# A change to a kernel

A Trainium2 kernel in Tile. Each change is traced through the code before it is run; then its result is given, and at the end why.

## The inputs

From the reference program:

~~~python
D_MODEL = 1024
BATCH = 1
SEQ = 2048
DEPTH = 1
CTX_LEN = 256
GRID_W = 64
D_MIX = 2 * D_MODEL
W_BR = D_MIX // 4
NORM_EPS = 1e-6
HY_ORDER = 2
HY_EMB = 33
HY_BANDS = (HY_EMB - 1) // 2
HY_HID = 64
HY_SHORT = 3
HY_TARGET = 1e-2
HY_MIN_DECAY = math.log(HY_TARGET) / 1.5
HY_MAX_DECAY = math.log(HY_TARGET) / 0.3
HY_EPS = 1e-6
RG_HEADS = 8
RG_HD = W_BR // RG_HEADS
RG_C = 8.0
RG_CONV = 4
HG_DK = 128
HG_HEADS = W_BR // HG_DK
HG_CHUNK = 64
M2_HD = 64
M2_HEADS = W_BR // M2_HD
M2_GROUPS = 2
M2_STATE = 128
M2_CONV = 4
M2_CHUNK = 64
M2_XBC = W_BR + 2 * M2_GROUPS * M2_STATE
PIECES = (3 * W_BR, W_BR, W_BR, W_BR, W_BR, W_BR, W_BR, W_BR, W_BR, M2_XBC, M2_HEADS, W_BR)
IN_COLS = sum(PIECES)
SPLIT_IDX = tuple(int(v) for v in np.cumsum(PIECES)[:-1])
kernel_name = 'hybrid_hyena_rglru_hgrn2_ssd_prefix'
_first_inputs = setup_inputs
_narrow_inputs = setup_inputs
~~~

The reference program's inputs, by name, type and shape:

~~~text
x: float32 [1, 2048, 1024]
c: float32 [1, 1024]
ctx: float32 [1, 256, 1024]
c_ctx: float32 [1024]
w_mod: float32 [1, 1024, 3072]
b_mod: float32 [1, 3072]
norm_w: float32 [1, 1024]
w_in: float32 [1, 1024, 7176]
w_out: float32 [1, 2048, 1024]
hy_conv_w: float32 [1, 3, 1536]
hy_conv_b: float32 [1, 1536]
hy_w1: float32 [1, 33, 64]
hy_b1: float32 [1, 64]
hy_w2: float32 [1, 64, 64]
hy_b2: float32 [1, 64]
hy_w3: float32 [1, 64, 2048]
hy_freq: float32 [1, 64]
hy_skip: float32 [1, 2, 512]
rg_conv_w: float32 [1, 2, 4, 512]
rg_conv_b: float32 [1, 2, 512]
rg_wa: float32 [1, 2, 8, 64, 64]
rg_ba: float32 [1, 2, 512]
rg_wx: float32 [1, 2, 8, 64, 64]
rg_bx: float32 [1, 2, 512]
rg_lam: float32 [1, 2, 512]
hg_lb: float32 [1, 2, 512]
hg_norm_w: float32 [1, 512]
m2_conv_w: float32 [1, 2, 4, 1024]
m2_conv_b: float32 [1, 2, 1024]
m2_dt_bias: float32 [1, 2, 8]
m2_a_log: float32 [1, 2, 8]
m2_d: float32 [1, 2, 8]
m2_norm_w: float32 [1, 512]
final_norm_w: float32 [1024]
~~~

## The kernel

This version passes the check below. Parts that the changes do not touch are left out, as marked.

~~~python
import math
from contextlib import ExitStack
from itertools import chain
import numpy as np
import concourse.bass as bass
import concourse.tile as tile
from concourse import mybir
from concourse._compat import with_exitstack
F32 = mybir.dt.float32
F32R = mybir.dt.float32r
I32 = mybir.dt.int32
BF16 = mybir.dt.bfloat16
AF = mybir.ActivationFunctionType
ALU = mybir.AluOpType
AX = mybir.AxisListType
PSUM = bass.MemoryType.PSUM
DRAM = bass.MemoryType.DRAM
D = 1024
KD = D // 128
NL = 2048
NC = 256
NT = NC + NL
W = 512
CH = 128
EPS = 1e-6
C_HY, C_GHY, C_RG, C_GRG, C_Q, C_FF, C_FB, C_V, C_GHG, C_XBC, C_DT, C_GM2 = (
    0, 1536, 2048, 2560, 3072, 3584, 4096, 4608, 5120, 5632, 6656, 6664)
def _layout():
    rows = {}
    n = 0
    for name, r in (
        ("c", 8), ("c_ctx", 8), ("b_mod", 24), ("norm_w", 8),
        ("hy_conv_w", 36), ("hy_conv_b", 12),
        ("rg_conv_w", 32), ("rg_conv_b", 8), ("rg_ba", 8), ("rg_bx", 8), ("rg_lam", 8),
        ("m2_conv_w", 64), ("m2_conv_b", 16), ("hg_lb", 8), ("hy_skip", 8),
    ):
        rows[name] = (n, r)
        n += r
    return rows, n
PROWS, NPROWS = _layout()
NPT = (NPROWS + 127) // 128
def host_constants():
    f = np.float32
    n = NL
    t = np.linspace(0.0, 1.0, n, dtype=f)[:, None]
    bands = np.linspace(1e-4, 15, 16, dtype=f)[None]
    ang = f(2.0 * math.pi / n) * np.arange(n, dtype=f)[:, None] * bands
    emb = np.concatenate([t, np.cos(ang), -np.sin(ang)], axis=-1).T
    zt = np.zeros((2, 64, n // 2))
    zt[:, :33] = emb.reshape(33, 2, n // 2).transpose(1, 0, 2)
    lo, hi = math.log(1e-2) / 1.5, math.log(1e-2) / 0.3
    deltas = np.abs(np.linspace(lo, hi, W, dtype=f))
    win = np.exp(-t * deltas).T
    win = np.concatenate([win, np.zeros((W, 1))], axis=1)
    n2 = np.arange(128)[:, None, None]
    k1 = np.arange(17)[None, :, None]
    k2 = np.arange(128)[None, None, :]
    ph = 2.0 * math.pi * ((n2 * (k1 + 32 * k2)) % 4096) / 4096.0
    ec, es = np.cos(ph), np.sin(ph)
    ef = np.stack([ec, es, -es], axis=2)
    eg = np.stack([ec, es - ec, -es - ec], axis=2)
    for k in (0, 16):
        eg[:, k] = np.stack([0.0 * ec[:, k], ec[:, k], -es[:, k]], axis=1)
    wk = np.where((np.arange(17) == 0) | (np.arange(17) == 16), 1.0, 2.0)[None, :, None] / 4096.0
    ict, ist = np.transpose(ec, (2, 1, 0)) * wk, np.transpose(es, (2, 1, 0)) * wk
    ei = np.stack([ict, ist, -ist], axis=2)
    d1 = np.zeros((8, 16, 32, 8))
    dk = np.zeros((4, 32, 32, 4))
    d2 = np.zeros((32, 4, 4, 16))
    n1 = np.arange(16)
    for j in range(32):
# ... lines 72 to 83 left out
    gt = (s[:, None] > s[None, :])
    lvl = np.zeros((2, 4, 32, 6, 32))
    u = np.arange(32)
    lvl[:, :, :, 0, :] = np.eye(32)
# ... lines 88 to 94 left out
    return {
        "k_zt": g(zt.reshape(128, n // 2)), "k_win": g(win),
        "k_ef": g(ef), "k_eg": g(eg), "k_ei": g(ei),
        "k_d1": g(d1.reshape(128, 256)), "k_d2": g(d2.reshape(128, 64)),
        "k_dk": g(dk.reshape(128, 128)),
        "k_tri": g(np.stack([ident, le, gt, le.T, gt.T], axis=1)),
        "k_t64": g(np.stack([le & near, gt & near, le.T & near, gt.T & near], axis=1)),
        "k_lvl": g(lvl.reshape(2, 128, 6 * 32).transpose(1, 0, 2)),
    }
def weave(*streams, stop=False):
    live = [[g, 0.0, total] for g, total in streams]
    while live:
        s = min(live, key=lambda t: t[1] / t[2])
        cost = next(s[0], None)
        if cost is not None:
            s[1] += max(cost, 1e-3)
            continue
        if stop and s[0] is streams[0][0]:
            return
        live.remove(s)
# ... lines 115 to 128 left out
def pipelined(streams):
    live = []
    for s in chain(streams, [None] * 8):
        live = ([s] if s is not None else []) + live
        kept = []
        for g in live:
            c = next(g, None)
            if c is not None:
                kept.append(g)
                yield c
        live = kept
def run(*streams):
    for g in streams:
        for _ in g:
            pass
class Kern:
    def __init__(self, ctx, tc, a):
        self.ctx, self.tc, self.nc, self.a = ctx, tc, tc.nc, a
        self.const = self.pool(ctx, "const")
        self.mid = None
        self.dr = ctx.enter_context(tc.tile_pool(name="dr", bufs=1, space=DRAM))
        self.pmap, self.turn, self.ready = {}, {}, {}
        self.silu = True
        self.evac = self.nc.scalar.copy
    def pool(self, e, name, bufs=1, side="left"):
        return e.enter_context(self.tc.tile_pool(name=name, bufs=bufs, side=side, reuse_waits="tile"))
    def banks(self, e, name, side, tags, more=False, **names):
        p = e.enter_context(self.tc.tile_pool(name=name, bufs=1, space=PSUM, side=side, reuse_waits="tile"))
        for n, t in chain(((t, t) for t in tags), names.items()):
            old = self.pmap.get(n, [])
            self.pmap[n] = [(p, t, tags[t])] * tags[t] + (old if more else [])
            if more:
                e.callback(self.pmap.__setitem__, n, old)
    def pst(self, name):
        slots = self.pmap[name]
        self.turn[name] = i = self.turn.get(name, -1) + 1
        p, tag, n = slots[i % len(slots)]
        return p.tile([128, 512], F32, tag=tag, name=name, bufs=n)
    def dt(self, name, shape):
        return self.dr.tile(list(shape), F32, tag=name, name=name)
    def mm(self, out, lhsT, rhs, start, stop):
        self.nc.tensor.matmul(out=out, lhsT=lhsT, rhs=rhs, start=start, stop=stop)
    def mm3(self, out, l, r, first, last):
        (lh, ll), (rh, rl) = l, r
        self.mm(out, lh, rh, first, False)
        self.mm(out, lh, rl, False, False)
        self.mm(out, ll, rh, False, last)
    def tr(self, out, in_):
        self.nc.tensor.transpose(out=out, in_=in_, identity=self.ident)
    def params(self):
        nc, a, const = self.nc, self.a, self.const
        tri = const.tile([128, 5, 128], F32, name="tri")
        nc.sync.dma_start(out=tri, in_=a["k_tri"])
        self.ident = tri[:, 0, :]
        self.tri = tri
        lvl = self.mid.tile([128, 2, 6, 32], F32, name="lvl")
        nc.sync.dma_start(out=lvl, in_=a["k_lvl"].rearrange("p d (l t) -> p d l t", l=6))
        self.lvl = lvl
        ones = const.tile([128, 128], F32, name="ones")
        nc.vector.memset(ones, 1.0)
        self.ones = ones
        cols = const.tile([128, NPT * 128], F32, name="cols")
        with ExitStack() as e:
            p = self.pool(e, "prm")
            for i in range(NPT):
                r = min(128, NPROWS - i * 128)
                t = p.tile([128, 128], F32, name=f"prow{i}")
                nc.sync.dma_start(out=t[:r], in_=a["params"][i * 128:i * 128 + r])
                q = self.pst("prt")
                nc.tensor.transpose(out=q[:, :r], in_=t[:r], identity=self.ident[:r, :r])
                nc.scalar.copy(out=cols[:, i * 128:i * 128 + r], in_=q[:, :r])
        self.cols = cols
        self.epsb = const.tile([128, 1], F32, name="epsb")
        nc.vector.memset(self.epsb, EPS)
    def col(self, name, i=0, n=None):
        o, r = PROWS[name]
        return self.cols[:, o + i:o + i + (n or 1)]
    def bcast_rows(self, dst, src, n):
        for o in range(0, n, 512):
            m = min(512, n - o)
            q = self.pst("bc")
            self.mm(q[:, :m], self.ones[0:1, :], src[0:1, o:o + m], True, True)
            self.nc.scalar.copy(out=dst[:, o:o + m], in_=q[:, :m])
    def rstd(self, out, ss, inv_n, pool, w, tag):
        nc = self.nc
        v = pool.tile([128, w], F32, tag=f"{tag}v", name=f"{tag}v")
        r = pool.tile([128, w], F32, tag=f"{tag}r", name=f"{tag}r")
        t = pool.tile([128, w], F32, tag=f"{tag}t", name=f"{tag}t")
        nc.vector.tensor_scalar(out=v, in0=ss, scalar1=inv_n, scalar2=EPS, op0=ALU.mult, op1=ALU.add)
        nc.scalar.activation(out=r, in_=v, func=AF.Sqrt)
        nc.vector.reciprocal(out=r, in_=r)
        nc.vector.tensor_tensor(out=t, in0=r, in1=r, op=ALU.mult)
        nc.vector.tensor_tensor(out=t, in0=t, in1=v, op=ALU.mult)
        nc.vector.tensor_scalar(out=t, in0=t, scalar1=-0.5, scalar2=1.5, op0=ALU.mult, op1=ALU.add)
        nc.vector.tensor_tensor(out=out, in0=r, in1=t, op=ALU.mult)
    def modulation(self, p):
        nc, a, const = self.nc, self.a, self.const
        self.sc = const.tile([128, 8, 2], F32, name="sc")
        self.sh = const.tile([128, 8, 2], F32, name="sh")
        self.gb = const.tile([128, D], F32, name="gb")
        cond = p.tile([128, 8, 32], F32, name="cond")
        nc.vector.memset(cond, 0.0)
        o, _ = PROWS["c"]
        sg = p.tile([128, 16], F32, name="csg")
        nc.scalar.activation(out=sg, in_=self.cols[:, o:o + 16], func=AF.Silu)
        nc.vector.tensor_copy(out=cond[:, :, 0:2], in_=sg.rearrange("p (s k) -> p k s", s=2))
        brow = p.tile([1, D], F32, name="brow")
        nc.sync.dma_start(out=brow, in_=a["b_mod"][0:1, 2 * D:3 * D])
        cols = p.tile([128, 32], F32, name="mcol")
        self.sel = p.tile([128, 1], F32, name="msel")
        nc.vector.tensor_reduce(
            out=self.sel, in_=self.ident.rearrange("p (k s) -> p k s", s=32)[:, :, 0:1].rearrange("p k s -> p (k s)"),
            op=ALU.add, axis=AX.X)
        for j in range(24):
            wt = p.tile([128, 8, 128], F32, tag="wm", name="wm", bufs=4)
# ... lines 244 to 248 left out
            r = p.tile([128, 128], F32, tag="mrow", name="mrow", bufs=2)
            nc.scalar.copy(out=r, in_=q[:, :128])
            if j < 16:
                t = q[:, 128:256]
                self.tr(t, r)
                tv = t.rearrange("p (k s) -> p s k", s=32)[:, 0:2]
                nc.vector.tensor_reduce(out=cols[:, 2 * j:2 * j + 2], in_=tv, op=ALU.add, axis=AX.X)
            else:
                c = slice((j - 16) * 128, (j - 15) * 128)
# ... lines 258 to 270 left out
    def h_tiles(self, n, pool, name):
        return [pool.tile([128, 8, n], F32R, tag=f"{w}{n}", name=f"{w}{name}", bufs=1) for w in ("hi", "lo")]
    def load_h(self, h, src, t0, n, s, xp):
        nc = self.nc
        hi, lo = h
        for u in range(0, n, 256):
            xt = [xp.tile([128, D], F32, tag="x", name="x", bufs=4) for i in range(2)]
            ss = xp.tile([128, 4], F32, tag="ss", name="ss", bufs=2)
            rs = xp.tile([128, 2], F32, tag="rs", name="rs", bufs=2)
            for i in range(2):
                nc.sync.dma_start(out=xt[i], in_=src[t0 + u + i * 128:t0 + u + (i + 1) * 128, :])
                for c in range(2):
                    sq = xp.tile([128, 2, 256], F32, tag="h", name="sq", bufs=2)
# ... lines 284 to 291 left out
            for k in range(0, 8, 2):
                q = self.pst("xT")
                t = xp.tile([128, 2, 256], F32, tag="h", name="h", bufs=2)
# ... lines 295 to 303 left out
                eng.tensor_tensor(
                    out=lo[:, k:k + 2, u:u + 256], in0=t, in1=hi[:, k:k + 2, u:u + 256], op=ALU.subtract)
                yield 0.44
    def spill(self):
        d = self.dt
        self.HY = [d(f"HY{i}", [W, NL]) for i in range(3)]
        self.G1 = d("G1", [128, 4, NL])
        self.U2 = d("U2", [128, 4, NT])
        self.G3 = d("G3", [128, 4, NL])
        self.Q = d("Q", [128, 4, NT])
        self.Z = [d("ZF", [128, 4, NT]), d("ZB", [128, 4, NT])]
        self.V = d("V", [NT, W])
        self.G8 = d("G8", [NL, W])
        self.X9 = d("X9", [128, 8, NT])
        self.DT = d("DT", [NT, 8])
        self.G11 = d("G11", [NL, W])
    def weights(self, c0, n, wp):
        nc = self.nc
        if c0 in self.ready:
            return self.ready.pop(c0)
        raw = wp.tile([128, 8, 260], F32, tag="wraw", name="wraw", bufs=1)
        nc.sync.dma_start(
            out=raw[:, :, :n], in_=self.a["w_in"][0, :, c0:c0 + n].rearrange("(k p) c -> p k c", p=128))
        hi = wp.tile([128, 8, 260], F32R, tag="whi", name="whi")
        lo = wp.tile([128, 8, 260], F32R, tag="wlo", name="wlo")
        self.evac(out=hi[:, :, :n], in_=raw[:, :, :n])
        nc.gpsimd.tensor_tensor(out=lo[:, :, :n], in0=raw[:, :, :n], in1=hi[:, :, :n], op=ALU.subtract)
        return hi, lo
    def gate(self, out, q):
        nc = self.nc
        if self.silu:
            nc.scalar.activation(out=out, in_=q, func=AF.Silu)
            return
        nc.scalar.activation(out=out, in_=q, func=AF.Sigmoid)
        nc.vector.tensor_tensor(out=out, in0=out, in1=q, op=ALU.mult)
    def conv_cm(self, c0, j):
        nc = self.nc
        def emit(w, block):
            (hi, lo), u0, n = block
            wh, wl = w
            t0 = u0 - NC
            first, last = t0 == 0, t0 + n == NL
            for r in (j, j + 1):
                q = self.pst("pq")
# ... lines 348 to 352 left out
                u = self.yp.tile([128, n + 4], F32, tag="hu", name="hu")
# ... lines 354 to 363 left out
                y = self.yp.tile([128, n + 4], F32, tag="hv", name="hv")[:, a:b]
                cw = lambda t: self.hcw[:, t, r:r + 1]
                nc.scalar.activation(out=y, in_=u[:, a + 1:b + 1], func=AF.Identity, scale=cw(1), bias=cw(3))
                for t in (0, 2):
# ... lines 368 to 371 left out
                    z = self.yp.tile([128, n + 4], F32, tag="hz", name="hz")[:, a:b]
# ... lines 373 to 375 left out
                if r >= 8:
                    g = self.yp.tile([128, n + 4], F32, tag="hg", name="hg")[:, a:b]
# ... lines 378 to 382 left out
    def cm(self, c0, j, dst, ep, gate=False, ctx=True, base=0):
        nc = self.nc
        def emit(w, block):
            (hi, lo), u0, n = block
            wh, wl = w
            for e in range(2):
# ... lines 389 to 394 left out
                st = ep.tile([128, 512], F32, tag="st", name="st")
# ... lines 396 to 403 left out
        def emit(w, block):
            (hi, lo), u0, nt = block
            wh, wl = w
            for i in range(nt // 128):
                q = self.pst("pt")
                t = slice(i * 128, (i + 1) * 128)
                for k in range(8):
                    self.mm3(q[:, :n], (hi[:, k, t], lo[:, k, t]), (wh[:, k, :n], wl[:, k, :n]), k == 0, k == 7)
                    if k < 7:
                        yield 0.33
                put(u0 + i * 128, q)
                yield 0.33
# ... lines 416 to 442 left out
    def cost(tasks, blocks):
        return sum(10.4 * b[2] / 512 for t in tasks for b in blocks if t[2] or b[1] >= NC)
    def columns(self, ep):
        nc = self.nc
        def put_v(o):
            def f(u, q):
                st = ep.tile([128, 260], F32, tag="sv", name="sv")
                self.evac(out=st[:, :256], in_=q[:, :256])
                nc.sync.dma_start(out=self.V[u:u + 128, o:o + 256], in_=st[:, :256])
            return f
        def put_gate(dst, wrow, o):
            def f(u, q):
                st = ep.tile([128, 260], F32, tag="sv", name="sv")
                self.gate(st[:, :256], q[:, :256])
                nc.gpsimd.tensor_tensor(out=st[:, :256], in0=st[:, :256], in1=wrow[:, o:o + 256], op=ALU.mult)
                nc.sync.dma_start(out=dst[u - NC:u - NC + 128, o:o + 256], in_=st[:, :256])
            return f
        def put_dg(u, q):
            st = ep.tile([128, 260], F32, tag="sv", name="sv")
            nc.scalar.copy(out=st[:, 0:8], in_=q[:, 0:8])
            nc.sync.dma_start(out=self.DT[u:u + 128, :], in_=st[:, 0:8])
            if u >= NC:
                self.gate(st[:, 8:260], q[:, 8:260])
                nc.sync.dma_start(out=self.G11[u - NC:u - NC + 128, 0:252], in_=st[:, 8:260])
        def put_g2(u, q):
            st = ep.tile([128, 260], F32, tag="sv", name="sv")
            self.gate(st, q[:, :260])
            nc.sync.dma_start(out=self.G11[u - NC:u - NC + 128, 252:512], in_=st)
# ... lines 471 to 484 left out
    def row(self, t, ap, name):
        n = t.shape[1]
        with ExitStack() as e_:
            p = self.pool(e_, f"row{name}")
            r = p.tile([1, n], F32, name=f"r{name}")
            self.nc.sync.dma_start(out=r, in_=ap)
            self.bcast_rows(t, r, n)
    def hy_mlp(self, hold, window):
        nc, a, tc = self.nc, self.a, self.tc
        self.hs = [hold.tile([128, NL], F32R, name=f"hs{i}") for i in range(2)]
        self.w3h = hold.tile([128, 4 * W], F32R, name="w3h")
        self.w3l = hold.tile([64, 4 * W], F32R, name="w3l")
        with ExitStack() as e_:
            p = self.pool(e_, "fl", side="right")
            zt = p.tile([128, NL // 2], F32, name="zt")
            nc.sync.dma_start(out=zt, in_=a["k_zt"])
            ws = p.tile([128, 259], F32, name="mlp")
            nc.sync.dma_start(out=ws, in_=a["mlp"])
            w1, w2, bf = ws[:, 0:128], ws[:, 128:256], ws[:, 256:259]
            w3 = p.tile([128, 4 * W], F32, name="w3")
            for e in range(2):
                nc.sync.dma_start(out=w3[e * 64:(e + 1) * 64, :], in_=a["hy_w3"][0])
            window(0)
            nc.gpsimd.tensor_copy(out=self.w3h, in_=w3)
            fb = p.tile([128, 2], F32, name="fb")
            nc.vector.tensor_scalar(out=fb, in0=bf[:, 0:2], scalar1=bf[:, 2:3], scalar2=None, op0=ALU.mult)
            nc.gpsimd.tensor_tensor(out=self.w3l, in0=w3[:64], in1=self.w3h[:64], op=ALU.subtract)
            h = p.tile([128, NL // 2], F32, name="h1")
            for layer in range(2):
                for b in range(2):
                    s = slice(b * 512, (b + 1) * 512)
                    q = self.pst("fq")
                    self.mm(q, *((w2, h[:, s]) if layer else (w1, zt[:, s])), True, True)
                    x = p.tile([128, 512], F32, tag="fx", name="fx", bufs=2)
                    kk = p.tile([128, 512], F32, tag="fk", name="fk", bufs=2)
                    nc.scalar.activation(
                        out=x, in_=q, func=AF.Identity, scale=bf[:, 2:3], bias=fb[:, layer:layer + 1])
                    if layer == 0:
                        self.sin(h[:, s], x, kk)
                        continue
                    o = x
                    self.sin(o, x, kk)
                    hi = p.tile([128, 512], F32R, tag="fh", name="fh", bufs=2)
                    lo = p.tile([128, 512], F32R, tag="fg", name="fg", bufs=2)
                    nc.scalar.copy(out=hi, in_=o)
                    nc.vector.tensor_tensor(out=lo, in0=o, in1=hi, op=ALU.subtract)
                    for e in range(2):
                        r = slice(e * 64, (e + 1) * 64)
                        c = slice(e * 1024 + b * 512, e * 1024 + (b + 1) * 512)
                        nc.scalar.copy(out=self.hs[0][0:64, c], in_=hi[r])
                        nc.vector.tensor_copy(out=self.hs[0][64:128, c], in_=lo[r])
            nc.gpsimd.tensor_copy(out=self.hs[1][:, 0:1], in_=self.hs[0][:, 0:1])
            nc.gpsimd.tensor_copy(out=self.hs[1][:, 1:1024], in_=self.hs[0][:, NL - 1:1024:-1])
            nc.vector.tensor_copy(out=self.hs[1][:, 1024:], in_=self.hs[0][:, 1024:0:-1])
    def hy_taps(self, z, win, o, ct):
        nc = self.nc
        ab = z.tile([128, 8], F32, tag="ab", name="ab", bufs=2)
        i = o * 4 + ct
        for n, (d, b) in enumerate(((0, 1), (1, 0), (1, 1), (0, 0))):
            t = z.tile([128, 1024], F32, tag="taps", name="taps", bufs=3)
            c0 = o * 2 * W + d * W + ct * 128
            for e in range(2):
                r = slice(b * 1024 + e * 512, b * 1024 + (e + 1) * 512)
                q = self.pst("fq")
                self.mm(q, self.w3h[:, c0:c0 + 128], self.hs[d][:, r], True, False)
                self.mm(q, self.w3l[:, c0:c0 + 128], self.hs[d][:64, r], False, True)
                w = win[:, NL - r.start:NL - r.stop:-1] if d else win[:, r]
                nc.vector.tensor_tensor(out=t[:, e * 512:(e + 1) * 512], in0=q, in1=w, op=ALU.mult)
                yield 0.86
            j = z.tile([128, 1024], BF16, tag="fj", name="fj", bufs=1)
            nc.scalar.activation(out=j, in_=t, func=AF.Abs, accum_out=ab[:, n:n + 1])
            if n == 3:
                nc.vector.tensor_reduce(out=ab[:, 4:5], in_=ab[:, 0:4], op=ALU.add, axis=AX.X)
                nc.vector.tensor_scalar(out=ab[:, 5:6], in0=ab[:, 4:5], scalar1=1e-6, scalar2=None, op0=ALU.add)
                nc.vector.reciprocal(out=self.hnr[:, i:i + 1], in_=ab[:, 5:6])
                nc.vector.scalar_tensor_tensor(
                    out=t[:, 0:1], in0=ab[:, 5:6], scalar=self.col("hy_skip", i), in1=t[:, 0:1],
                    op0=ALU.mult, op1=ALU.add)
            nc.sync.dma_start(out=self.KT[o][ct][:, d * NL + b * 1024:d * NL + (b + 1) * 1024], in_=t)
        yield 0.0
    def conv_setup(self):
        nc = self.nc
        nc.vector.tensor_copy(out=self.hcw[:, 0:3], in_=self.col("hy_conv_w", 0, 36).rearrange("p (t j) -> p t j", t=3))
        nc.vector.tensor_copy(out=self.hcw[:, 3], in_=self.col("hy_conv_b", 0, 12))
        nc.vector.tensor_tensor(
            out=self.hcw[:, :, 4:12], in0=self.hcw[:, :, 4:12],
            in1=self.hnr.unsqueeze(1).to_broadcast([128, 4, 8]), op=ALU.mult)
    def hy_load(self, z, u, i):
        if u < 8:
            src = self.KT[u % 2][u // 2].rearrange("(g c) (m n) -> (c m) g n", c=4, m=32)
            self.zz[u, i] = z.tile([128, 16, 128], F32, tag="zz", name="zz", bufs=3)
            self.nc.sync.dma_start(out=self.zz[u, i], in_=src[:, i * 16:i * 16 + 16])
    def hy_spectrum(self, z, eg, dk, u):
        nc = self.nc
        o, cq = u % 2, u // 2
        A = z.tile([128, 32, 128], F32, tag="A", name="A", bufs=1)
        for g in range(0, 32, 4):
            if g % 16 == 0:
                self.hy_load(z, u + (g + 16) // 32, 1 - g // 16)
                zz = self.zz[u, g // 16]
            q = self.pst("f1")
            for i in range(4):
                self.mm(q[:, i * 128:(i + 1) * 128], zz[:, g % 16 + i, :], dk, True, True)
            out = A[:, :, g * 4:g * 4 + 16].rearrange("p j (g c) -> p g j c", c=4)
            in_ = q.rearrange("p (g j c) -> p g j c", g=4, j=32)
            if g % 8:
                nc.vector.tensor_copy(out=out, in_=in_)
            else:
                nc.scalar.copy(out=out, in_=in_)
            yield 0.87
        for k in (0, 16) + tuple(range(1, 16)):
            jr, ji = self.jj(k)
            if k % 3 == 1 and k < 16:
                S = z.tile([128, 3, 128], F32, tag="AS", name="AS", bufs=2)
                nc.gpsimd.tensor_tensor(
                    out=S, in0=A[:, 2 * k:2 * k + 5:2], in1=A[:, 2 * k + 1:2 * k + 6:2], op=ALU.add)
# ... lines 601 to 607 left out
            ks = z.tile([128, 2, 128], F32, tag="ks", name="ks", bufs=4)
            if ji is None:
                nc.scalar.copy(out=ks, in_=q3[:, 1:3])
            else:
                t = z.tile([128, 128], F32, tag="kt", name="kt", bufs=2)
# ... lines 613 to 618 left out
    def jj(k1):
        return (0, None) if k1 == 0 else (1, None) if k1 == 16 else (2 * k1, 2 * k1 + 1)
    def sin(self, out, x, k):
        nc = self.nc
        big = 1.5 * 2.0 ** 23
        c1 = 6.28125
        nc.vector.tensor_scalar(out=k, in0=x, scalar1=1.0 / (2 * math.pi), scalar2=big, op0=ALU.mult, op1=ALU.add)
        nc.vector.tensor_scalar(out=k, in0=k, scalar1=big, scalar2=None, op0=ALU.subtract)
        for c in (c1, 2 * math.pi - c1):
            nc.vector.scalar_tensor_tensor(out=x, in0=k, scalar=-c, in1=x, op0=ALU.mult, op1=ALU.add)
        pi = float(np.nextafter(np.float32(math.pi), np.float32(0)))
        nc.vector.tensor_scalar(out=x, in0=x, scalar1=pi, scalar2=-pi, op0=ALU.min, op1=ALU.max)
        nc.scalar.activation(out=out, in_=x, func=AF.Sin)
    def fft1(self, A, c0, zs, d1, eng):
        nc = self.nc
        q = self.pst("f1")
        for i, zt in enumerate(zs):
            self.mm(q[:, i * 256:(i + 1) * 256], zt, d1, True, True)
        n = len(zs)
        dst = A[:, :, c0:c0 + 8 * n].rearrange("p j (g c) -> p g j c", c=8)
        src = q[:, :n * 256].rearrange("p (g j c) -> p g j c", g=n, j=32)
        if eng:
            nc.vector.tensor_copy(out=dst, in_=src)
        else:
            nc.scalar.copy(out=dst, in_=src)
    def hy_fft(self, p, v, ea, pa):
        nc, a = self.nc, self.a
        self.BH = self.dt("BH", [W, NL])
        zview = lambda t, i: t[i * 32:(i + 1) * 32, :].rearrange("(g c) (m n) -> (c m) g n", c=8, m=16)
        d1 = p.tile([128, 256], F32, name="d1")
        nc.sync.dma_start(out=d1, in_=a["k_d1"])
        d2 = p.tile([128, 64], F32, name="d2")
        nc.sync.dma_start(out=d2, in_=a["k_d2"])
        for hf in range(2):
            A = pa.tile([128, 32, 256], F32, tag="A", name="A")
            B = p.tile([128, 64, 32, 4], F32, tag="B", name="B")
            for i in range(8):
                z = v.tile([128, 4, 128], F32, tag="z", name="z")
# ... lines 657 to 666 left out
    def hy_freq(self, hf, o, k1, v, A, B):
# ... lines 668 to 670 left out
        ks = v.tile([128, 2, 256], F32, tag="ks", name="ks")
        nc.sync.dma_start(out=ks, in_=self.KS[o][:, k1, :, ch])
        ef = v.tile([128, 3, 128], F32, tag="ef", name="ef")
        nc.sync.dma_start(out=ef, in_=a["k_ef"][:, k1])
        ei = v.tile([128, 3, 128], F32, tag="ei", name="ei")
# ... lines 676 to 683 left out
        t1 = v.tile([128, 2, 256], F32, tag="t1", name="t1")
        t2 = v.tile([128, 2, 256], F32, tag="t2", name="t2")
        y = v.tile([128, 2, 256], F32, tag="y", name="y")
        kb = lambda s: ks[:, s].unsqueeze(1).to_broadcast([128, 2, 256])
        nc.vector.tensor_tensor(out=t1, in0=x3, in1=kb(0), op=ALU.mult)
        nc.vector.tensor_tensor(out=t2, in0=x3, in1=kb(1), op=ALU.mult)
        nc.gpsimd.tensor_tensor(out=y[:, 0], in0=t1[:, 0], in1=t2[:, 1], op=ALU.subtract)
        nc.gpsimd.tensor_tensor(out=y[:, 1], in0=t1[:, 1], in1=t2[:, 0], op=ALU.add)
        yield 1.73
# ... lines 693 to 705 left out
    def hy_back(self, hf, o, i, v, A, B, d1, d2, zview):
        nc = self.nc
        xg = v.tile([128, 4, 128], F32, tag="xg", name="xg")
        nc.sync.dma_start(out=xg, in_=zview(self.HY[o + 1], hf * 8 + i))
        T = v.tile([128, 2, 512], F32, tag="T", name="T")
# ... lines 711 to 722 left out
        z = v.tile([128, 4, 128], F32, tag="z", name="z")
# ... lines 724 to 731 left out
    def exp(self, out, y, pool, shape, tag):
        nc = self.nc
        n = pool.tile(shape, F32, tag=f"{tag}n", name=f"{tag}n")
        s = pool.tile(shape, I32, tag=f"{tag}s", name=f"{tag}s")
        stt = lambda o, i, c, j, o0, o1: nc.vector.scalar_tensor_tensor(
            out=o, in0=i, scalar=c, in1=j, op0=o0, op1=o1)
        ts = lambda o, i, c0, c1, o0, o1: nc.vector.tensor_scalar(
            out=o, in0=i, scalar1=c0, scalar2=c1, op0=o0, op1=o1)
        magic = 1.5 * 2.0 ** 23
        ts(n, y, math.log2(math.e), magic, ALU.mult, ALU.add)
        nc.vector.tensor_scalar(out=n, in0=n, scalar1=magic, scalar2=None, op0=ALU.subtract)
        ts(s, n, 2.0 ** 23, 127 * 2.0 ** 23, ALU.mult, ALU.add)
        stt(y, n, -0.693359375, y, ALU.mult, ALU.add)
        stt(y, n, 0.693359375 - math.log(2.0), y, ALU.mult, ALU.add)
        yield 0.1
        nc.vector.tensor_scalar(out=n, in0=y, scalar1=1.0 / 5040, scalar2=None, op0=ALU.mult)
        for f in (720, 120, 24, 6, 2, 1):
            stt(n, n, 1.0 / f, y, ALU.add, ALU.mult)
        stt(out, n, 1.0, s.bitcast(F32), ALU.add, ALU.mult)
        yield 0.1
    def softplus(self, out, x, pool, shape, tag):
        nc = self.nc
        t = lambda n: pool.tile(shape, F32, tag=f"{tag}{n}", name=f"{tag}{n}")
        e, w, z = t("e"), t("w"), t("z")
        nc.scalar.activation(out=w, in_=x, func=AF.Abs)
        nc.vector.tensor_scalar(out=w, in0=w, scalar1=-1.0, scalar2=-87.0, op0=ALU.mult, op1=ALU.max)
        yield from self.exp(e, w, pool, shape, tag + "x")
        nc.vector.tensor_scalar(out=w, in0=e, scalar1=2.0, scalar2=None, op0=ALU.add)
        nc.vector.reciprocal(out=w, in_=w)
# ... lines 761 to 770 left out
    def rg_weights(self, pool):
        nc, a = self.nc, self.a
        self.rgw = pool.tile([128, 2, 2, 4, 128], F32, name="rgw", bufs=1)
        nc.gpsimd.memset(self.rgw, 0.0)
        for g, nm in enumerate(("rg_wa", "rg_wx")):
            for e in range(2):
                for d in range(2):
                    nc.sync.dma_start(
                        out=self.rgw[e * 64:(e + 1) * 64, g, d, :, e * 64:(e + 1) * 64],
                        in_=a[nm][0, d].rearrange("(t e) i j -> e i t j", e=2)[e])
    def rg_setup(self):
        nc, const = self.nc, self.const
        self.rgs = const.tile([128, 2, 8], F32, name="rgs")
        with ExitStack() as e_:
            p = self.pool(e_, "rgp")
            x = p.tile([128, 8], F32, name="rlx")
            sp = p.tile([128, 8], F32, name="rlsp")
            nc.vector.tensor_scalar(
                out=x, in0=self.col("rg_lam", 0, 8), scalar1=-1.0, scalar2=None, op0=ALU.mult)
            run(self.softplus(sp, x, p, [128, 8], "rl"))
            nc.vector.tensor_scalar(out=self.rgs[:, 0], in0=sp, scalar1=-8.0, scalar2=None, op0=ALU.mult)
            nc.vector.tensor_scalar(out=self.rgs[:, 1], in0=sp, scalar1=4.0, scalar2=None, op0=ALU.mult)
    def rg(self, p):
        self.BR = self.dt("BR", [128, 4, NL])
        self.YR = self.dt("YR", [128, 4, NL])
        self.queued = None
        self.rgst = p.tile([128, 2, 4], F32, name="rgst", bufs=1)
# ... lines 798 to 806 left out
    def rg_front(self, p, d, t0, n):
        nc = self.nc
        lat = t0 >= 0
        seq0, seqn = (NC, NL) if lat else (0, NC)
        t0 = max(t0, 0)
        u = p.tile([128, 4, 515], F32, tag="ru", name="ru", bufs=1)
# ... lines 813 to 820 left out
        for c in range(4):
            if c % 2 == 0:
                xs.append(p.tile([128, 2, 512], F32, tag="rxc", name="rxc", bufs=4)[:, :, :n])
# ... lines 824 to 833 left out
    def queue(self, ins):
        if self.queued is not None:
            self.tc.add_manual_dep(
                ins.ins, self.queued.ins.name,
                mybir.DependencyInfo(mybir.DependencyClass.NoSync, mybir.DependencyReason.DATA))
        self.queued = ins
    def rg_unit(self, p, st):
        nc = self.nc
        d, t0, n, lat, xs = st
        T = lambda nm, b: p.tile([128, 2, 512], F32, tag=nm, name=nm, bufs=b)[:, :, :n]
        rs, aas = [], []
        for c in range(4):
# ... lines 846 to 849 left out
            gi = p.tile([128, 512], F32, tag="rgi", name="rgi", bufs=2)[:, :n]
# ... lines 851 to 889 left out
    def hg_setup(self):
        nc, const = self.nc, self.mid
        self.hlb = const.tile([128, 2, 8], F32, name="hlb")
        lb, om = self.hlb[:, 0], self.hlb[:, 1]
        x = self.col("hg_lb", 0, 8)
        with ExitStack() as e_:
            p = self.pool(e_, "hgp")
            e = p.tile([128, 8], F32, name="hle")
            sm = p.tile([128, 8], F32, name="hls")
            nc.vector.tensor_tensor(out=e, in0=x, in1=x, op=ALU.subtract)
            nc.scalar.activation(out=e, in_=e, func=AF.Exp)
            nc.vector.reciprocal(out=sm, in_=e)
            nc.vector.tensor_tensor(out=e, in0=e, in1=sm, op=ALU.mult)
            nc.vector.tensor_tensor(out=lb, in0=e, in1=e, op=ALU.subtract)
            nc.vector.tensor_scalar(out=om, in0=lb, scalar1=-1.0, scalar2=1.0, op0=ALU.mult, op1=ALU.add)
        self.att = [const.tile([128, 4, 128], F32, name=f"att{d}") for d in range(2)]
        for t in self.att:
            nc.gpsimd.memset(t, 0.0)
        self.YF = self.dt("YF", [NL, W])
        self.YH = self.dt("YH", [NL, W])
        self.hss = self.const.tile([128, 16, 4], F32, name="hss")
        self.S = {}
# ... lines 912 to 927 left out
    def hg_front(self, p, hd, d, u0, n):
# ... lines 929 to 934 left out
        z = p.tile([128, 512], F32, tag="gz", name="gz")[:, :n]
        nc.sync.dma_start(out=z, in_=self.Z[d][:, hd, u0:u0 + n])
        v = p.tile([128, 4, 128], F32, tag="gv", name="gv")[:, :m]
        nc.sync.dma_start(out=v, in_=self.V[u0:u0 + n, hc].rearrange("(c s) e -> s c e", s=128))
        X = p.tile([128, 2, 512], F32, tag="gX", name="gX")
        tot = p.tile([128, 1024], F32, tag="gt", name="gt")
# ... lines 941 to 946 left out
        if lat:
            q = p.tile([128, 512], F32, tag="gq", name="gq")
# ... lines 949 to 953 left out
    def hg_levels(self, p, st):
# ... lines 955 to 957 left out
        if lat:
            lq = [self.pst("lq0"), self.pst("lq1")]
            aq = self.pst("aq")
            w = p.tile([128, 6, 4, 32], F32, tag="gw", name="gw", bufs=1)
            def level(l):
                lv = lq[l // 3].rearrange("p (l c t) -> p l c t", l=4, t=32)
                for c in range(m):
                    for b in range(4):
                        s = slice(c * 128 + b * 32, c * 128 + b * 32 + 32)
                        self.mm(lv[b * 32:(b + 1) * 32, l % 3, c, :], X[:, ik, s], X[:, iq, s], True, True)
                return m * 4 * 0.023
            def masked(e):
                nc.vector.tensor_tensor(
                    out=w[:, 3 * e:3 * e + 3, :m],
                    in0=lq[e].rearrange("p (l c t) -> p l c t", l=4, t=32)[:, :3, :m],
                    in1=self.lvl[:, d, 3 * e:3 * e + 3].unsqueeze(2).to_broadcast([128, 3, m, 32]), op=ALU.mult)
            def top(h):
                for c in range(m):
                    for b in range(0, 128, 2 * h):
                        s0, t0 = (b, b + h) if d == 0 else (b + h, b)
                        self.mm(aq[s0:s0 + h, c * 128 + t0:c * 128 + t0 + h],
                                X[:, ik, c * 128 + s0:c * 128 + s0 + h],
                                X[:, iq, c * 128 + t0:c * 128 + t0 + h], True, True)
                return 0.25
# ... lines 982 to 1005 left out
        if lat:
            at = self.att[d]
            a32 = p.tile([128, 4, 32], F32, tag="ga", name="ga")
            nc.vector.tensor_reduce(
                out=a32[:, :m], in_=w[:, :, :m].rearrange("p l c t -> p c t l"), op=ALU.add, axis=AX.X)
            for b in range(4):
                s = slice(b * 32, (b + 1) * 32)
# ... lines 1013 to 1018 left out
    def hg_back(self, p, st):
# ... lines 1020 to 1025 left out
        kt = p.tile([128, 4, 128], F32, tag="gk", name="gk")[:, :m]
# ... lines 1027 to 1035 left out
        for c in order:
            s = slice(c * 128, (c + 1) * 128)
            S = Ss[c] = self.S.get((hd, d))
            S2 = p.tile([128, 128], F32, tag="gS", name="S", bufs=6)
            if c == order[-1]:
                S2 = self.mid.tile([128, 128], F32, tag=f"S{hd}{d}", name="S", bufs=2)
# ... lines 1042 to 1047 left out
        if lat:
# ... lines 1049 to 1058 left out
            y = p.tile([128, 4, 128], F32, tag="gy", name="gy")
# ... lines 1060 to 1064 left out
            else:
                nc.sync.dma_start(out=y[:, :m], in_=yd(self.YF))
                nc.vector.tensor_tensor(out=y[:, :m], in0=y[:, :m], in1=ov[:, :m], op=ALU.add)
                sq = p.tile([128, 128], F32, tag="gs", name="gs")
# ... lines 1069 to 1073 left out
    def m2_conv(self, p):
# ... lines 1075 to 1077 left out
        for j in range(8):
            ctx = j < 6
            u = nxt
            for d in range(2):
                cw = lambda t: self.col("m2_conv_w", d * 32 + t * 8 + j)
                for t0, n in ([(-1, NC)] if ctx else []) + [(0, 1024), (1024, 1024)]:
                    b0 = 3 if t0 < 0 else 6 + NC + t0
                    y = p.tile([128, 1024], F32, tag="my", name="my", bufs=5)[:, :n]
# ... lines 1086 to 1098 left out
    def m2_load(self, p, j):
        nc = self.nc
        u = p.tile([128, NT + 9], F32, tag="mu", name="mu", bufs=2)
# ... lines 1102 to 1105 left out
        raw = p.tile([128, NL], F32, tag="mr", name="mr", bufs=1)
# ... lines 1107 to 1111 left out
    def m2_setup(self, p):
        nc, a = self.nc, self.a
        nch = NT // CH
        N = 8 * nch
        self.MP = self.dt("MP", [128, 10 * N + 16])
        T = lambda n, *sh: p.tile(list(sh), F32, name=n)
# ... lines 1118 to 1145 left out
        nc.vector.tensor_scalar(
            out=al, in0=bc[:, 16:32], scalar1=-87.0, scalar2=89.0, op0=ALU.max, op1=ALU.min)
        yield from self.exp(ea, al, p, [128, 16], "me")
        nc.vector.tensor_scalar(out=ea, in0=ea, scalar1=-1.0, scalar2=None, op0=ALU.mult)
        rows = (slice(0, 36), slice(64, 100))
# ... lines 1151 to 1170 left out
        for r, st in zip(rows, (1, -1)):
            v = at[r][:, :, ::st]
            nc.vector.tensor_tensor(out=v[:, :, 1:], in0=cs[r][:, :, 1:], in1=cs[r][:, :, :63], op=ALU.subtract)
            nc.vector.tensor_copy(out=v[:, :, 0:1], in_=cs[r][:, :, 0:1])
        tt = T("mtt", 128, 8)
# ... lines 1176 to 1204 left out
        for d, st in enumerate((1, -1)):
            for e in range(2):
                for o, z0, n in ((2, 0, 16), (0, 48, 2)):
                    nc.vector.tensor_tensor(
                        out=tf[:, d, e, o:o + n][:, ::st], in0=sc[:, d, z0 + e + 1:z0 + e + 2 * n:2],
                        in1=sc[:, d, z0 + e:z0 + e + 2 * n - 1:2], op=ALU.subtract)
        tx = T("mtx", 8, 4 * N)
        nc.vector.tensor_tensor(
# ... lines 1213 to 1229 left out
    def m2_load_setup(self, const):
        nc = self.nc
        nch = NT // CH
        N = 8 * nch
        mp = const.tile([128, 10 * N + 16], F32, name="mpr")
# ... lines 1235 to 1239 left out
        R = lambda nm: [const.tile([128, nch, 8], F32R, name=f"{nm}{d}") for d in range(2)]
        self.mAh, self.mAl = R("mAh"), R("mAl")
        for d in range(2):
            A = mp[:, 5 * d * N:(5 * d + 1) * N].rearrange("p (q h) -> p q h", h=8)
            nc.gpsimd.tensor_copy(out=self.mAh[d], in_=A)
            nc.gpsimd.tensor_tensor(out=self.mAl[d], in0=A, in1=self.mAh[d], op=ALU.subtract)
        self.trir = const.tile([128, 5, 128], F32R, name="trir")
        nc.gpsimd.tensor_copy(out=self.trir, in_=self.tri)
        self.MS = {}
        self.YM0 = self.dt("YM0", [NL, W])
        self.YM = self.dt("YM", [NL, W])
    def m2_scan(self, p):
        seq = [(0, 0), (0, 1), (1, 1), (1, 0)] + [(0, q) for q in range(2, 18)] + [(1, q) for q in range(17, 1, -1)]
        nxt = yield from self.m2_front(p, *seq[0])
        for i in range(len(seq)):
            st, nxt = nxt, None
            if i + 1 < len(seq):
                nxt = yield from self.m2_front(p, *seq[i + 1])
            yield from self.m2_back(p, st)
    def m2_front(self, p, d, q):
        nc = self.nc
        lat = q >= 2
        if (q % 2 == 0) == (d == 0):
            nj = 8 if lat else 6
            self.cx = p.tile([128, 8, 256], F32, tag="cx", name="cx")
            nc.sync.dma_start(
                out=self.cx[:, :nj], in_=self.XC[d][:, :nj, q // 2 * 256:q // 2 * 256 + 256])
        X = self.cx[:, :, q % 2 * 128:(q % 2 + 1) * 128]
# ... lines 1268 to 1270 left out
        if lat:
            R = [p.tile([128, 8, 128], F32R, tag=f"cR{i}", name="cR") for i in range(2)]
# ... lines 1273 to 1281 left out
        xd = p.tile([128, 512], F32, tag="cxd", name="cxd")
        nc.vector.tensor_tensor(out=h3(xd), in0=h3(xq), in1=hb(self.mdt[d][:, q]), op=ALU.mult)
        xw = p.tile([128, 512], F32, tag="cxw", name="cxw")
        nc.gpsimd.tensor_tensor(out=h3(xw), in0=h3(xd), in1=hb(self.mED[d][:, q]), op=ALU.mult)
        bt = p.tile([128, 256], F32, tag="cbt", name="cbt")
# ... lines 1287 to 1289 left out
        if lat:
            y = p.tile([128, 512], F32, tag="cy", name="cy")
# ... lines 1292 to 1294 left out
            gm = p.tile([128, 2, 128], F32, tag="cgm", name="cgm")
# ... lines 1296 to 1298 left out
            L = p.tile([128, 8, 128], F32, tag="cL", name="cL")
            for g in range(2):
                hs = slice(g * 4, g * 4 + 4)
                sq = self.pst("sq")
                for i, r in enumerate(R):
                    self.mm(sq, self.trir[:, 2 if d == 0 else 4], r[:, hs].rearrange("p h t -> p (h t)"), i == 0, i == 1)
                nc.scalar.activation(out=L[:, hs].rearrange("p h t -> p (h t)"), in_=sq, func=AF.Exp)
                nc.vector.tensor_tensor(
                    out=L[:, hs], in0=L[:, hs], in1=gm[:, g].unsqueeze(1).to_broadcast([128, 4, 128]), op=ALU.mult)
                yield 0.6
        return d, q, lat, X, xd, xw, bt, y, L
    def m2_back(self, p, st):
# ... lines 1311 to 1314 left out
        S = self.MS.get(d)
        if lat:
# ... lines 1317 to 1319 left out
            t = p.tile([128, 512], F32, tag="ct", name="ct")
# ... lines 1321 to 1327 left out
            if d == 1:
                t2 = p.tile([128, 512], F32, tag="ct2", name="ct2")
# ... lines 1330 to 1339 left out
        S2 = p.tile([128, 512], F32, tag=f"cS{d}", name="cS")
# ... lines 1341 to 1347 left out
    def out_rows(self, r):
        self.fw, self.m2w = r.tile([128, D], F32, name="fw"), r.tile([128, W], F32, name="m2w")
        self.row(self.fw, self.a["final_norm_w"].unsqueeze(0), "fw")
        self.row(self.m2w, self.a["m2_norm_w"][0:1, :], "m2w")
        self.wo = {}
    def out_weights(self, p, v, ks):
        nc, a = self.nc, self.a
        for k in ks:
            wh = p.tile([128, D], F32R, name=f"woh{k}")
            wl = p.tile([128, D], F32R, name=f"wol{k}")
            w = v.tile([128, D], F32, tag="xr", name="wr")
            nc.sync.dma_start(out=w, in_=a["w_out"][0, k * 128:(k + 1) * 128, :])
            nc.vector.tensor_tensor(out=w, in0=w, in1=self.gb, op=ALU.mult)
            nc.scalar.copy(out=wh, in_=w)
            (nc.vector if k % 2 else nc.gpsimd).tensor_tensor(out=wl, in0=w, in1=wh, op=ALU.subtract)
            self.wo[k] = wh, wl
            yield 1.0
    def out_tiles(self, x, out, v, order, rest):
        nc = self.nc
        self.hrs = v.tile([128, 64], F32, name="hrs", bufs=1)
        self.rstd(self.hrs, self.hss.rearrange("p t h -> p (t h)"), 1.0 / 128, v, 64, "hr")
        T = lambda nm, n=W, bufs=2: v.tile([128, n], F32, tag=nm, name=nm, bufs=bufs)
# ... lines 1370 to 1399 left out
    def out_source(self, v, j, i):
        nc = self.nc
        t = slice(i * 128, (i + 1) * 128)
        T = lambda nm, n=W, bufs=2: v.tile([128, n], F32, tag=nm, name=nm, bufs=bufs)
# ... lines 1404 to 1435 left out
        hi = v.tile([128, W], F32R, tag="bh", name="bh", bufs=6)
        lo = v.tile([128, W], F32R, tag="bl", name="bl", bufs=6)
        nc.scalar.copy(out=hi, in_=b)
        (nc.vector if j >= 2 else nc.gpsimd).tensor_tensor(out=lo, in0=b, in1=hi, op=ALU.subtract)
        return hi, lo
@with_exitstack
def tile_hybrid_mixer(ctx, tc, a, out):
    K = Kern(ctx, tc, a)
# ... lines 1444 to 1446 left out
    K.mid = K.pool(md, "mid")
# ... lines 1448 to 1451 left out
    A, B = [A0, A1], [B0, B1]
    def load(blk):
        blk[0] = K.h_tiles(512, hp[(blk[1] - NC) // 512 % 2], "l")
        yield from K.load_h(blk[0], x, blk[1] - NC, 512, 0, xp[0])
    K.hgw = K.const.tile([128, W], F32, name="hgw")
    K.edge = K.const.tile([128, 12, 2], F32, name="edge")
    K.hnr = K.const.tile([128, 8], F32, name="hnr")
    K.hcw = K.const.tile([128, 4, 12], F32, name="hcw")
    with ExitStack() as e:
        K.banks(e, "ps0", "left", {"sb": 5}, fq="sb", f1="sb", kq="sb")
        fs, z = K.pool(e, "fs"), K.pool(e, "fz")
        K.KS = [K.dt(f"KS{o}", [128, 17, 2, W]) for o in range(2)]
        K.KT = [[K.dt(f"KT{o}{ct}", [128, 2 * NL]) for ct in range(4)] for o in range(2)]
        eg = fs.tile([128, 17, 3, 128], F32, name="egk")
        dk = fs.tile([128, 128], F32, name="dk")
        K.zz = {}
        spectrum = lambda u: K.hy_spectrum(z, eg, dk, u)
        with ExitStack() as r, ExitStack() as m:
            hold, tp = K.pool(r, "hold", side="right"), K.pool(r, "ft", side="right")
            K.win = {}
            def window(ct):
                K.win[ct] = tp.tile([128, NL + 1], F32, tag="win", name="win")
                nc.sync.dma_start(out=K.win[ct], in_=a["k_win"][ct * 128:(ct + 1) * 128])
            K.hy_mlp(hold, window)
            K.params()
            def taps(u):
                if u % 2 == 0 and u:
                    window(u // 2)
                yield from K.hy_taps(tp, K.win[u // 2], u % 2, u // 2)
            mod = K.modulation(K.pool(m, "mod"))
            weave((chain(taps(0), taps(1)), 14.0), (mod, 1.6), stop=True)
            nc.sync.dma_start(out=dk, in_=a["k_dk"])
            nc.sync.dma_start(out=eg, in_=a["k_eg"])
            K.hy_load(z, 0, 0)
            K.row(K.hgw, a["hg_norm_w"][0:1, :], "hgw")
            K.spill()
            K.hg_setup()
            K.rg_setup()
            for u in range(6):
# ... lines 1491 to 1503 left out
    with ExitStack() as e:
        cp = K.pool(e, "hc")
        C = [None, 0, 256]
        def load_c():
            C[0] = K.h_tiles(256, cp, "c")
            yield from K.load_h(C[0], cx, 0, 256, 1, xp[0])
        run(K.project(part, [A0, C, A1], wp, head=(chain(load_c(), load(A1)), 6.0), then=ghy[0]))
# ... lines 1511 to 1519 left out
        K.silu = False
        K.yp, K.conv = K.pool(e, "yc", 2), nc.vector
        weave((K.hg_scan(p, ctxs + fwd[:8]), 8 * 6.0 + 8 * 0.7),
              (K.project(part, A, wp, then=gates[0]), K.cost(part, A)))
    K.silu = True
    with ExitStack() as e:
        xp[0] = K.pool(e, "hx2")
        run(K.project(gates, A, wp, tail=(load(B0), 4.0)))
# ... lines 1528 to 1533 left out
        K.evac = nc.vector.tensor_copy
        p = K.pool(e, "rg", 2)
        K.rg_weights(p)
        weave((K.rg(p), 66.0), (K.project(hg, B, wp, then=xbc[0]), K.cost(hg, B)))
# ... lines 1538 to 1541 left out
        K.silu, K.evac = False, nc.scalar.copy
        K.yp, K.conv = K.pool(e, "yc", 2), nc.gpsimd
        weave((K.hg_scan(p, fwd[8:] + bwd), 24 * 6.0), (K.project(part, B, wp, then=rest[0]), K.cost(part, B)))
    md.close()
    K.silu, K.evac = True, nc.scalar.copy
# ... lines 1547 to 1551 left out
        K.yp, K.conv = K.pool(e, "yc", 2), nc.gpsimd
# ... lines 1553 to 1576 left out
_OUT = "out_0_dram"
def kernel(**inputs):
# ... lines 1579 to 1583 left out
    w1, w2 = named["hy_w1"][0], named["hy_w2"][0]
    mlp = np.zeros((128, 259), w1.dtype)
    for e in range(2):
        mlp[e * 64:e * 64 + 33, e * 64:e * 64 + 64] = w1
# ... lines 1588 to 1590 left out
    arrays["mlp"] = mlp
    arrays["params"] = np.concatenate([named[k].reshape(-1, 128) for k in PROWS], axis=0)
    arrays.update(host_constants())
    arrays = {f"in_{k}_dram": v for k, v in arrays.items()}
    nc = bacc.Bacc("TRN2", target_bir_lowering=False, num_devices=1)
    a = {}
    for k, v in arrays.items():
        a[k[3:-5]] = nc.dram_tensor(k, v.shape, mybir.dt.from_np(v.dtype), kind="ExternalInput").ap()
    out = nc.dram_tensor(_OUT, (1, NL, D), F32, kind="ExternalOutput").ap()
# ... lines 1600 to 1604 left out
~~~

## The check

Each version is built for the chip and then run in the instruction-level simulator with its race detector on. The run must end, and the outputs must be finite and agree with the reference within bounds. A version can fail by a data race, a semaphore race, a deadlock, NaN or inf, wrong values, a read of memory that it has not written, or a refusal by the build. The simulator fills memory that was never written with NaN and refuses most reads of bytes that still belong to an earlier tile. Tile gives a tile its slot at its first write; tiles of one tag take their slots in the order in which the code first writes them, while other ready work may be reordered; a deadlock over slots is found when the kernel is built.

## Change 1, to the kernel above

~~~diff
--- before.py
+++ after.py
@@ -50,8 +50,8 @@
     zt[:, :33] = emb.reshape(33, 2, n // 2).transpose(1, 0, 2)
     lo, hi = math.log(1e-2) / 1.5, math.log(1e-2) / 0.3
     deltas = np.abs(np.linspace(lo, hi, W, dtype=f))
-    win = np.exp(-t * deltas).T
-    win = np.concatenate([win, np.zeros((W, 1))], axis=1)
+    win = np.concatenate([np.exp(-t[:512] * deltas).T, np.exp(-t[512:513] * deltas).T] +
+                         [np.exp(-t[i:i + 1] * deltas).T for i in range(0, n, 512)], axis=1)
     n2 = np.arange(128)[:, None, None]
     k1 = np.arange(17)[None, :, None]
     k2 = np.arange(128)[None, None, :]
@@ -533,7 +533,8 @@
                         c = slice(e * 1024 + b * 512, e * 1024 + (b + 1) * 512)
                         nc.scalar.copy(out=self.hs[0][0:64, c], in_=hi[r])
                         nc.vector.tensor_copy(out=self.hs[0][64:128, c], in_=lo[r])
-            nc.gpsimd.tensor_copy(out=self.hs[1][:, 0:1], in_=self.hs[0][:, 0:1])
+            nc.gpsimd.tensor_tensor(
+                out=self.hs[1][:, 0:1], in0=self.hs[0][:, 0:1], in1=self.hs[0][:, 0:1], op=ALU.subtract)
             nc.gpsimd.tensor_copy(out=self.hs[1][:, 1:1024], in_=self.hs[0][:, NL - 1:1024:-1])
             nc.vector.tensor_copy(out=self.hs[1][:, 1024:], in_=self.hs[0][:, 1024:0:-1])
     def hy_taps(self, z, win, o, ct):
@@ -548,8 +549,10 @@
                 q = self.pst("fq")
                 self.mm(q, self.w3h[:, c0:c0 + 128], self.hs[d][:, r], True, False)
                 self.mm(q, self.w3l[:, c0:c0 + 128], self.hs[d][:64, r], False, True)
-                w = win[:, NL - r.start:NL - r.stop:-1] if d else win[:, r]
-                nc.vector.tensor_tensor(out=t[:, e * 512:(e + 1) * 512], in0=q, in1=w, op=ALU.mult)
+                w, i = (win[:, 512:0:-1], 3 - r.start // 512) if d else (win[:, 0:512], r.start // 512)
+                nc.vector.scalar_tensor_tensor(
+                    out=t[:, e * 512:(e + 1) * 512], in0=q, scalar=win[:, 513 + i:514 + i], in1=w,
+                    op0=ALU.mult, op1=ALU.mult)
                 yield 0.86
             j = z.tile([128, 1024], BF16, tag="fj", name="fj", bufs=1)
             nc.scalar.activation(out=j, in_=t, func=AF.Abs, accum_out=ab[:, n:n + 1])
@@ -1470,7 +1473,7 @@
             hold, tp = K.pool(r, "hold", side="right"), K.pool(r, "ft", side="right")
             K.win = {}
             def window(ct):
-                K.win[ct] = tp.tile([128, NL + 1], F32, tag="win", name="win")
+                K.win[ct] = tp.tile([128, 517], F32, tag="win", name="win")
                 nc.sync.dma_start(out=K.win[ct], in_=a["k_win"][ct * 128:(ct + 1) * 128])
             K.hy_mlp(hold, window)
             K.params()
~~~

### Trace

1. The hunks in order.
 - `host_constants`: `win` goes from (512, 2049) to (512, 512 + 1 + 4) = (512, 517): 512 decays, the decay at t[512], then four block factors at t[0], t[512], t[1024], t[1536].
 - `hy_mlp`: column 0 of `hs[1]` becomes `hs[0][:, 0:1] - hs[0][:, 0:1]` on GpSimd instead of a copy.
 - `hy_taps`: the window multiply becomes a `scalar_tensor_tensor` on `q` (PSUM tag "sb"), a per-partition scalar `win[:, 513 + i:514 + i]` and a 512-column `w`. The names `w` and `i` are assigned inside the `e` loop.
 - `window`: tile tag "win" in pool "ft" shrinks from 2049 to 517 columns.

2. Do the host shape and the DMA agree? `np.exp(-t[:512] * deltas).T` is (512, 512), `t[512:513]` gives (512, 1), and `range(0, n, 512)` with n = 2048 gives four (512, 1) pieces. The sum is 517, equal to `tp.tile([128, 517], ...)`. Row slices `ct*128:(ct+1)*128` for ct 0..3 fill all 128 partitions. The conversion `g` is in the left-out part of `host_constants`, but it is applied to `win` as before. This closes.

3. Is the forward window the same? For d = 0, r.start is 0, 512, 1024 or 1536, so the index is 0, 1, 2 or 3 and the scalar column is 513 to 516. Tap c = r.start + j gets exp(-t[j]δ)·exp(-t[r.start]δ). As t is a linspace, this is exp(-t[c]δ) up to rounding. Closed by `win[:, 0:512], r.start // 512`.

4. Is the reversed window the same? The old slice gave element 2048 - c. The new `win[:, 512:0:-1]` gives element 512 - j, with factor index 3 - r.start/512.
 - First block, r.start = 0: factor t[1536], total 512 - j + 1536 = 2048 - j.
 - Third block, r.start = 1024: factor t[512], total 1024 - j = 2048 - (1024 + j).
 - Last block, r.start = 1536: factor t[0], total 512 - j, last element 1.
 All agree except c = 0, where the old column 2048 was the appended zero and the product is now nonzero.

5. Is the zero at c = 0 replaced? `hs[1][:, 0:1]` is now x - x, which is 0 for finite x, over all 128 partitions. Both matmuls of block 0 with d = 1 read that column (`self.hs[d][:, r]` and `self.hs[d][:64, r]`), so `q[:, 0]` is 0 and the tap is 0. Its source `hs[0][:, 0:1]` is written by the ScalarE and VectorE copies of e = 0, b = 0 before this instruction in code order, and Tile tracks that dependency. This closes.

6. Are the new operands legal? The subtract has F32R inputs and output in SBUF on GpSimd, with no PSUM. The `scalar_tensor_tensor` has one PSUM tensor input, `q`; the Trainium skill's PSUM page allows VectorE at most one, and says pointer scalars do not count. `w` and the scalar both start at partition 0 in SBUF. The reversed slice stays within columns 1..512, and the scalar column is at most 516, inside 517. This closes.

7. Does any later line use the name that the `e` loop now assigns? Before the loop stands `i = o * 4 + ct`. After it, under `if n == 3`, stand `out=self.hnr[:, i:i + 1]` and `scalar=self.col("hy_skip", i)`. The assignment `w, i = ...` runs in the same function, so it overwrites that local. The values by hand:
 - n = 0, (d, b) = (0, 1): e = 0 gives i = 2, e = 1 gives i = 3.
 - n = 1, (1, 0): i = 3, then 2.
 - n = 2, (1, 1): i = 1, then 0.
 - n = 3, (0, 0): r.start = 0 gives i = 0, r.start = 512 gives i = 1.
 When `if n == 3` is reached, i is 1 whatever o and ct are.

8. What follows for `hnr`? `K.hnr = K.const.tile([128, 8], F32, name="hnr")` has eight columns. `taps(u)` passes o = u % 2 and ct = u // 2; in the old code the index o*4 + ct took a different value for each pair, covering 0..7. Now every call writes `hnr[:, 1:2]`, and columns 0 and 2..7 get no writer in any printed line. No printed memset covers `hnr`.

9. Who reads `hnr`? `conv_setup` has `in1=self.hnr.unsqueeze(1).to_broadcast([128, 4, 8])`, multiplied into `self.hcw[:, :, 4:12]`. That is all eight columns, seven of them never written. Its call is in the left-out part of `tile_hybrid_mixer`, yet `hcw` feeds `conv_cm` through `cw(1)` and `cw(3)`, and its only printed writer is `conv_setup`. The const pool is the first pool opened and holds its space, so those bytes hold the simulator's NaN fill. Any schedule meets this, as the missing writers are absent from the program.

10. The skip term is affected too: `self.col("hy_skip", i)` uses column 1 for every (o, ct), a finite error in tap 0 of seven of the eight pairs. It would be seen only in the outputs, after the read in step 9.

11. Does the smaller tile matter for slots? Tag "win" keeps its name and its single default buffer, and each `window(u // 2)` still writes before its `taps`. Space only shrinks. This closes.

12. Weighing: the window factorisation and the zeroed column hold. The reuse of `i` leaves seven columns of `hnr` unwritten, and the VectorE multiply in `conv_setup` reads them; this is certain and comes before any output comparison. NaN spreading into the conv weights, and the wrong skip, are consequences or come later. The forecast is a failure by a read of memory never written.

Verdict before the run: it reads memory that it has not written, or goes out of bounds (chance of passing: 3 in 100).

### Result

The version read memory that it had not written, or went out of bounds.

~~~text
RuntimeError: Attempt to read data for sbuf tensor hnr_71 (id: 8) accessed memory that's partially uninitialized
~~~

## Trying a fix

Step 7 of the trace found this fault, and steps 8 and 9 carry it to the message: `hnr_71` is the [128, 8] tile `hnr`, of which only column 1 is ever written. The block factor's index needs a name of its own, so that `i = o * 4 + ct` survives to `if n == 3`.

~~~diff
--- before.py
+++ after.py
@@ -550,7 +550,7 @@
                 self.mm(q, self.w3h[:, c0:c0 + 128], self.hs[d][:, r], True, False)
                 self.mm(q, self.w3l[:, c0:c0 + 128], self.hs[d][:64, r], False, True)
-                w, i = (win[:, 512:0:-1], 3 - r.start // 512) if d else (win[:, 0:512], r.start // 512)
+                w, f = (win[:, 512:0:-1], 3 - r.start // 512) if d else (win[:, 0:512], r.start // 512)
                 nc.vector.scalar_tensor_tensor(
-                    out=t[:, e * 512:(e + 1) * 512], in0=q, scalar=win[:, 513 + i:514 + i], in1=w,
+                    out=t[:, e * 512:(e + 1) * 512], in0=q, scalar=win[:, 513 + f:514 + f], in1=w,
                     op0=ALU.mult, op1=ALU.mult)
                 yield 0.86
~~~

With the factor index named `f`, `i` stays `o * 4 + ct`, so the eight calls of `hy_taps` write `hnr` columns 0 to 7 and pick their own skip columns. `f` is used nowhere else in the printed `hy_taps`. No tile or instruction is added. The remaining risk is a hidden second fault: rounding of the factored window, or the F32R subtract that zeroes column 0 of `hs[1]`. Both look harmless, so a pass is expected. Chance of passing: 93 in 100.

The patched version passed the check.

The run confirms that renaming the index to `f` is enough for the check; the patched version was not run on a chip. The patch cures the fault, adds no order and gives up nothing. "of which only column 1 is ever written" holds for the printed lines. The "eight calls" rest partly on the left-out body of `for u in range(6)`. The factored window and the zeroed column passed together; no run tested either alone.

## Why change 1 failed

The deciding rule is Python's: a function has one local per name, so an assignment inside a loop is what a use after the loop sees. The refusal of unwritten bytes is the simulator's. Before the change no loop in `hy_taps` assigned `i`: its locals there were `n`, `d`, `b`, `t`, `c0`, `e`, `r`, `q`, `w` and `j`.

A chip would be harmed (not run): by the code, seven columns of leftover SBUF bytes would scale `hcw`, and `self.col("hy_skip", i)` would take column 1 for every pair.

The trace in hindsight. The forecast was right, by the real cause. Step 7 decided it, and steps 8 and 9 carried it to the unwritten columns and their reader; all three hold. Recounted, the 517 columns, the factor columns 513 to 516, the reversed sums 2048 - j and 1024 - j, and the seven wrong skips of eight also hold. Step 9 rested on a left-out line for the call of `conv_setup`; the message confirms that some instruction reads `hnr`, without naming it. The wrong skip column of step 10 is absent from the patched version, since `i` is no longer reassigned. The failing run does not itself test the window factorisation or the zeroed column; the patched version keeps both and passed.

To carry over. When a change assigns a name in a function, search that function for every use that can run after the assignment, on a later trip of a loop too, and work out the value the name holds there.
